# A change to a kernel

A Trainium2 kernel in raw Bass for eight cores. Each change is traced through the code before it is run; then its result is given, and at the end why.

## The inputs

From the reference program:

~~~python
D_MODEL = 1024
BATCH = 1
SEQ = 2048
DEPTH = 1
CHUNK = 64
Q_BLOCK = 128
CONV_WIDTH = 31
D_CONV = D_MODEL // 2
N_HEADS = 4
HEAD_DIM = 64
V_DIM = 2 * HEAD_DIM
D_ATTN = N_HEADS * V_DIM
D_QK = N_HEADS * 2 * HEAD_DIM
N_BRANCH = 2
EPS = 1e-6
IN_GROUPS = (2 * D_CONV, D_CONV, D_QK, D_QK, D_ATTN, D_ATTN, N_BRANCH * D_MODEL)
D_IN = 2 * D_CONV + D_CONV + 2 * D_QK + 2 * D_ATTN + N_BRANCH * D_MODEL
kernel_name = "hybrid_conformer_conv_diff_attn_gated_block"
_drawn_inputs = setup_inputs
def setup_inputs(seed: int = 0) -> dict:
    key = jax.random.key(seed)
    ks = jax.random.split(key, 17)
    n = jax.random.normal
    L = DEPTH
    return {
        "x": n(ks[0], (BATCH, SEQ, D_MODEL), jnp.float32),
        "w_in": n(ks[1], (L, D_MODEL, D_IN), jnp.float32) * D_MODEL ** -0.5,
        "conv_w": n(ks[2], (L, CONV_WIDTH, D_CONV), jnp.float32) * CONV_WIDTH ** -0.5,
        "conv_b": n(ks[3], (L, D_CONV), jnp.float32) * 0.01,
        "conv_ln_g": 1.0 + 0.05 * n(ks[4], (L, D_CONV), jnp.float32),
        "conv_ln_b": 0.01 * n(ks[5], (L, D_CONV), jnp.float32),
        "w_conv_proj": n(ks[6], (L, D_CONV, D_MODEL), jnp.float32) * D_CONV ** -0.5,
        "lambda_q1": 0.1 * n(ks[7], (L, HEAD_DIM), jnp.float32),
        "lambda_k1": 0.1 * n(ks[8], (L, HEAD_DIM), jnp.float32),
        "lambda_q2": 0.1 * n(ks[9], (L, HEAD_DIM), jnp.float32),
        "lambda_k2": 0.1 * n(ks[10], (L, HEAD_DIM), jnp.float32),
        "subln_g": 1.0 + 0.05 * n(ks[11], (L, V_DIM), jnp.float32),
        "w_attn_proj": n(ks[12], (L, D_ATTN, D_MODEL), jnp.float32) * D_ATTN ** -0.5,
        "w_out": n(ks[13], (L, D_MODEL, D_MODEL), jnp.float32) * D_MODEL ** -0.5,
        "norm_pre_g": 1.0 + 0.05 * n(ks[14], (L, D_MODEL), jnp.float32),
        "norm_post_g": 1.0 + 0.05 * n(ks[15], (L, D_MODEL), jnp.float32),
    }
def setup_inputs(seed=0):
    import zlib
    import numpy as np
    out = dict(_drawn_inputs(seed))
    spreads = {}
    factors = {'conv_b': 7.372,
     'conv_ln_b': 8.0,
     'lambda_k1': 21.696,
     'lambda_q2': 21.562,
     'lambda_k2': 40.224,
     'lambda_q1': 8.0}
    for name, (base, spread) in spreads.items():
        noise = np.random.default_rng([zlib.crc32(name.encode()), seed]).standard_normal(out[name].shape)
        drawn = base * np.exp(spread * noise) if base else spread * noise
        out[name] = __import__('jax').numpy.asarray(drawn.astype(out[name].dtype))
    for name, factor in factors.items():
        out[name] = (out[name] * factor).astype(out[name].dtype)
    return out
~~~

## The kernel

This version passes the check below. Parts that the changes do not touch are left out, as marked.

~~~python
import numpy as np
import concourse.bass as bass
from concourse import mybir
F32 = mybir.dt.float32
F32R = mybir.dt.float32r
ALU = mybir.AluOpType
ACT = mybir.ActivationFunctionType
CORES = 8
P = 128
SEQ = 2048
D_MODEL = 1024
D_CONV = 512
# ... lines 13 to 23 left out
KD = D_MODEL // P
CT = D_CONV // P
# ... lines 26 to 28 left out
OWN_T = OWN * SEG
# ... lines 30 to 33 left out
A_IN, B_IN, KEY, VALUE, Z_CONV, QUERY, Z_ATTN, GATE0, GATE1, GATE2, GATE3, CONV_OUT = range(12)
GROUPS = 12
CHUNKS = 4
CHUNK_COLS = 1024
LATE_CHUNKS = 4 + KD
GROUP_COLUMN = {A_IN: 0, B_IN: 512, Z_CONV: 1024, QUERY: 1536, KEY: 2048, VALUE: 2560, Z_ATTN: 3072,
                GATE0: 3584, GATE1: 4096, GATE2: 4608, GATE3: 5120}
STREAM = (A_IN, Z_CONV, QUERY, Z_ATTN, GATE0, GATE1, GATE2, GATE3, CONV_OUT)
# ... lines 42 to 56 left out
SMALL = CT * (TAPS + 3) + 2
# ... lines 58 to 81 left out
def middle_jobs():
# ... lines 83 to 90 left out
    jobs = [("zc", c) for c in range(CT)] + tokens(0) + [("q", c) for c in range(CT)]
# ... lines 92 to 134 left out
LAST_JOB = {A_IN: ("a", 3), B_IN: ("b", 3), Z_CONV: ("zc", 3), QUERY: ("q", CT - 1), Z_ATTN: ("za", 1),
            GATE0: ("g0", 1), GATE1: ("g1", 1), GATE2: ("g2", 1), GATE3: ("g3", 1)}
# ... lines 137 to 160 left out
def program(nc, ctx, dram):
# ... lines 162 to 172 left out
    taps = small[:, 0:CT * TAPS].rearrange("p (c t) -> p c t", c=CT)
    conv_bias, ln_gain, ln_bias = (small[:, CT * (TAPS + n):CT * (TAPS + n + 1)] for n in range(3))
# ... lines 175 to 207 left out
    own_hi = fixed("own_hi", [P, KD, OWN_T], F32R)
    own_lo = fixed("own_lo", [P, KD, OWN_T], F32R)
# ... lines 210 to 212 left out
    x_parts = mem.at("x_parts", ro, [P, X_SLOTS, 2, KD, P], F32R)
    x_raw = [mem.at(f"x_raw{u}", ro + 8 * KB * u + 4 * KB, [P, KD, P]) for u in range(X_SLOTS)]
# ... lines 215 to 226 left out
    kv_hi = [mem.at(f"kv_hi{n}", r0 + 32 * KB * n, [P, KD, BANK], F32R) for n in range(2)]
    kv_lo = [mem.at(f"kv_lo{n}", r0 + 32 * KB * n + 16 * KB, [P, KD, BANK], F32R) for n in range(2)]
    kv_raw = [mem.at(f"kv_raw{n}", r0 + 32 * KB * n + 16 * KB, [P, KD, BANK]) for n in range(2)]
# ... lines 230 to 240 left out
    own_all = mem.at("own_all", values_at, [P, KD * (OWN_T + 1)])
    norm_g, own_first = own_all[:, 0:KD], own_all[:, 0:KD + OWN_T]
    own_raw = own_all[:, KD:].rearrange("p (k n) -> p k n", k=KD)
    squared_at = values_at + 4 * KD * (OWN_T + 1)
# ... lines 245 to 254 left out
    conv_in = fixed("conv_in", [P, CT, OWN_T])
    ln_rows = mem.at("ln_rows", values_at + 16 * KB, [P, OWN, D_CONV])
    conv_out_at = place[0]
    conv_out = fixed("conv_out", [P, CT, OWN * P])
    conv_lo = mem.at("conv_lo", conv_out_at, [P, CT, OWN * P], F32R)
    z_conv_at = place[0]
    z_conv = fixed("z_conv", [P, CT, OWN * P])
    conv_hi = mem.at("conv_hi", z_conv_at, [P, CT, OWN * P], F32R)
# ... lines 263 to 269 left out
        half = 8 * KB * (s % 2)
# ... lines 271 to 275 left out
    late_hi = [mem.at(f"late_hi{n}", at[0], [P, D_MODEL], F32R) for n, at in enumerate(late_at)]
    late_lo = [mem.at(f"late_lo{n}", at[1], [P, D_MODEL], F32R) for n, at in enumerate(late_at)]
    late_raw = [mem.at(f"late_raw{n}", at[1], [P, D_MODEL]) for n, at in enumerate(late_at)]
    attn_hi = mem.at("attn_hi", ro + 16 * KB, [P, OWN, CT, P], F32R)
    attn_lo = mem.at("attn_lo", ro + 20 * KB, [P, OWN, CT, P], F32R)
    mixed_at = [q_parts_at, values_at + 24 * KB]
    mixed = [mem.at(f"mixed{i}", at, [P, D_MODEL]) for i, at in enumerate(mixed_at)]
    gate_back = mem.at("gate_back", distance_at, [P, OWN, D_MODEL])
    conv_back = mem.at("conv_back", r0 + 32 * KB, [P, OWN, D_MODEL])
    x_own = mem.at("x_own", values_at, [P, OWN, D_MODEL])
    post_g = mem.at("post_g", q_raw_at, [P, D_MODEL])
    mixed_parts_at = [r0 + 48 * KB, values_at + 8 * KB]
    mixed_hi = [mem.at(f"mixed_hi{i}", at, [P, KD, P], F32R) for i, at in enumerate(mixed_parts_at)]
    mixed_lo = [mem.at(f"mixed_lo{i}", at + 4 * KB, [P, KD, P], F32R) for i, at in enumerate(mixed_parts_at)]
    gained = mem.at("gained", values_at + 16 * KB, [P, OWN, D_MODEL])
    squares = mem.at("squares", r0 + 16 * KB, [P, OWN, 2, BANK])
    banks = ctx.enter_context(nc.psum_tensor("banks", [P, BANKS, BANK], F32))
    def sem(name):
        return ctx.enter_context(nc.semaphore(name))
    filled = [sem(f"filled{b}") for b in range(BANKS)]
    drained = [sem(f"drained{b}") for b in range(BANKS)]
# ... lines 297 to 303 stand in the diff
    w_hi_ready, w_lo_ready, w_used = sem("w_hi_ready"), sem("w_lo_ready"), sem("w_used")
    b_loaded = [sem(f"b_loaded{j}") for j in range(CHUNKS)]
    b_hi_ready, b_lo_ready = sem("b_hi_ready"), sem("b_lo_ready")
    kv_loaded = [[sem(f"kv_loaded{n}{j}") for j in range(CHUNKS)] for n in range(2)]
    kv_hi_ready = [sem(f"kv_hi_ready{n}") for n in range(2)]
    kv_lo_ready = [sem(f"kv_lo_ready{n}") for n in range(2)]
    rows_loaded = [sem("rows_loaded_early"), sem("rows_loaded_late0"), sem("rows_loaded_late1")]
    own_mean_ready, own_rstd_ready, diag_ready = sem("own_mean_ready"), sem("own_rstd_ready"), sem("diag_ready")
    ssq_ready, mean_sq_ready = sem("ssq_ready"), sem("mean_sq_ready")
    rstd_ready, value_scale_ready = sem("rstd_ready"), sem("value_scale_ready")
    b_sigmoid, conv_in_ready, conv_step, z_silu = sem("b_sigmoid"), sem("conv_in_ready"), sem("conv_step"), sem("z_silu")
    ln_step, ln_var_ready, ln_rstd_ready = sem("ln_step"), sem("ln_var_ready"), sem("ln_rstd_ready")
    conv_act, conv_hi_ready, conv_lo_ready = sem("conv_act"), sem("conv_hi_ready"), sem("conv_lo_ready")
    sub_gain_set, attn_gate_set = sem("sub_gain_set"), sem("attn_gate_set")
    gate_spilled = [sem(f"gate_spilled{n}") for n in range(4)]
    gate_c_loaded, conv_spilled = sem("gate_c_loaded"), sem("conv_spilled")
    lam_step, lam_exp = sem("lam_step"), sem("lam_exp")
    x_loaded = [sem(f"x_loaded{u}") for u in range(X_SLOTS)]
    rstd_stored, rstd_loaded = sem("rstd_stored"), sem("rstd_loaded")
    kt_hi_ready, kt_lo_ready = sem("kt_hi_ready"), sem("kt_lo_ready")
    x_hi_ready, x_lo_ready = sem("x_hi_ready"), sem("x_lo_ready")
# ... lines 325 to 343 left out
    def wait_filled(engine, job):
        b, count = PLACE[job]
        engine.wait_ge(filled[b], count)
    def wait_drained(engine, job):
        b, count = PLACE[job]
        engine.wait_ge(drained[b], count)
    def drains(job):
        return drained[PLACE[job][0]]
    def wait_late_split(engine, chunk):
        engine.wait_ge(late_lo_ready, chunk + 1)
    def wait_used(engine, n):
        group, j = STREAM[n // CHUNKS], n % CHUNKS
        if j == CHUNKS - 1:
            wait_filled(engine, LAST_JOB[group])
        else:
            engine.wait_ge(w_used, (CHUNKS - 1) * (n // CHUNKS) + j + 1)
    def x_high(t):
        return x_parts[:, SLOT[t], 0, :, :]
    def x_low(t):
        return x_parts[:, SLOT[t], 1, :, :]
    def wait_x(engine, ready, t):
        engine.wait_ge(ready, LOAD_ORDER.index(t) + 1)
    def column_turn(g, h):
        return N_HEADS * (g - 1) + h
    def group_columns(g):
# ... lines 369 to 374 stand in the diff
        return 0 if t < EARLY_ROWS else 1 + (t - EARLY_ROWS) % 2
    def rows_tile(t):
        return rows_early if t < EARLY_ROWS else rows_late[(t - EARLY_ROWS) % 2]
    block = ctx.enter_context(nc.Block())
    @block.sync
    def _(sp):
        def load_halves(j):
            for half in range(2):
                part = slice(half * BANK, (half + 1) * BANK)
                sp.dma_start(w_raw[j][:, part], dram["w_early"][CHUNKS * A_IN + j, :, part])\
                    .then_inc((half_loaded[j], w_loaded[j])[half], 16)
        def load_constants():
            sp.dma_start(small_all[:, :], dram["small"]).then_inc(const_loaded, 16)
            wait_filled(sp, ("b", CT - 1))
            sp.dma_start(lam_in[:, :, :].rearrange("p n d -> p (n d)"), dram["lambdas"]).then_inc(lam_loaded, 16)
        def load_stream(group, chunks=range(CHUNKS)):
            for j in chunks:
                n = stream_at(group, j)
                if n >= RING:
                    wait_used(sp, ring_before(n))
                sp.dma_start(w_raw[ring_slot(n)][:, :], dram["w_early"][CHUNKS * group + j, :, :])\
                    .then_inc(w_loaded[ring_slot(n)], 16)
# ... lines 397 to 412 left out
        def load_rows(t):
            if t == 0:
                sp.wait_ge(summed_step, 2 * CHUNKS - 1)
                sp.wait_ge(own_lo_ready, KD)
            elif t < EARLY_ROWS:
                sp.wait_ge(ssq_ready, t)
            elif t < EARLY_ROWS + 2:
                wait_filled(sp, ("yc", OWN - 1, 1))
            else:
                sp.wait_ge(ssq_ready, t - 1)
            sp.dma_start(rows_tile(t)[:, :], dram["x_rows"][t, :, :]).then_inc(rows_loaded[rows_slot(t)], 16)
# ... lines 424 to 436 left out
        for j in range(CHUNKS):
            load_halves(j)
        for j in range(CHUNKS):
            load_b(j)
        load_stream(Z_CONV)
        load_x(0)
        for j in range(CHUNKS):
            load_kv(0, j)
        load_rows(0)
        for j in range(CHUNKS):
            load_kv(1, j)
        load_constants()
        load_x(1)
        load_rows(1)
        load_stream(QUERY)
        load_rows(2)
        load_x(2)
        load_rows(3)
        load_stream(Z_ATTN)
        load_rows(4)
# ... lines 457 to 468 stand in the diff
        spill_gates(2)
        load_stream(CONV_OUT, (1,))
        load_x(7)
        for t in (4, 5, 6):
            load_x(t)
        load_stream(CONV_OUT, (2, 3))
        spill_gates(3)
        load_x(10)
        sp.wait_ge(ssq_ready, EARLY_ROWS)
        for n in range(2):
            sp.wait_ge(gate_spilled[n], 16)
            if n == 0:
                sp.wait_ge(gate_spilled[3], 16)
            sp.dma_start(gate_c[:, :, n * BANK:(n + 1) * BANK], dram["gate_spill"][n]).then_inc(gate_c_loaded, 16)
        turn_rstd(1)
        load_x(11)
        load_rows(8)
        load_rows(9)
        for i in range(OWN):
            for half in range(2):
# ... lines 489 to 491 left out
        load_rows(10)
        load_x(9)
        load_rows(11)
        load_x(14)
        load_rows(12)
        load_x(15)
        turn_rstd(2)
        for t in (13, 14, 15):
            load_rows(t)
# ... lines 501 to 547 left out
            wait_drained(sp, job)
        for n in range(2):
            sp.wait_ge(gate_spilled[2 + n], 16)
        wait_filled(sp, ("p_t", STEPS - 2, key_blocks(STEPS - 2) - 1))
        sp.wait_ge(conv_spilled, 16)
        load_back(0)
        for n in range(LATE_CHUNKS - 2, LATE_CHUNKS):
            load_late(n)
        load_back(1)
        wait_filled(sp, ("pv", STEPS - 1))
        sp.dma_start(x_own[:, :, :], dram["own_rows"].rearrange("i p d -> p i d")).then_inc(x_own_loaded, 16)
        for i in range(OWN):
            for half in range(2):
                sp.wait_ge(y_ready, 2 * i + half + 1)
                cols = slice(half * BANK, (half + 1) * BANK)
                sp.dma_start(dram["y"][i, :, cols], gained[:, i, cols]).then_inc(y_stored, 16)
        sp.wait_ge(y_stored, 16 * OWN * 2)
    @block.scalar
    def _(act):
        def split_own(k):
            act.wait_ge(own_loaded[k], 16)
# ... lines 569 to 574 stand in the diff
                .then_inc(squared_ready, 1)
        def split_half(j, half):
            part = slice(half * BANK, (half + 1) * BANK)
            act.wait_ge((half_loaded[j], w_loaded[j])[half], 16)
            nc.scalar.copy(w_hi[j][:, part], w_raw[j][:, part]).then_inc((half_hi_ready, w_hi_ready)[half], 1)
        def split_w(group, chunks=range(CHUNKS)):
            for j in chunks:
                n = stream_at(group, j)
                slot = ring_slot(n)
                act.wait_ge(w_loaded[slot], 16 * ring_turn(n))
                nc.scalar.copy(w_hi[slot][:, :], w_raw[slot][:, :]).then_inc(w_hi_ready, 1)
        def split_b(j):
            act.wait_ge(b_loaded[j], 16)
            nc.scalar.copy(b_hi[j][:, :], b_raw[j][:, :]).then_inc(b_hi_ready, 1)
        def split_kv(n, j):
            act.wait_ge(kv_loaded[n][j], 16)
            for k in (2 * j, 2 * j + 1):
                nc.scalar.activation(kv_hi[n][:, k, :], kv_raw[n][:, k, :], ACT.Copy, scale=norm_g[:, k:k + 1])\
                    .then_inc(kv_hi_ready[n], 1)
        def split_x(t):
            act.wait_ge(x_loaded[SLOT[t]], 16 * turn_in_slot(t))
            nc.scalar.copy(x_high(t), x_raw[SLOT[t]][:, :, :]).then_inc(x_hi_ready, 1)
        def measure(t):
            turn = t + 1 if t < EARLY_ROWS else (t - EARLY_ROWS) // 2 + 1
            act.wait_ge(rows_loaded[rows_slot(t)], 16 * turn)
            nc.scalar.activation(rows_tile(t)[:, :], rows_tile(t)[:, :], ACT.Square, accum_out=ssq[:, t:t + 1])\
                .then_inc(ssq_ready, 1)
# ... lines 602 to 612 left out
        def conv_swish():
            act.wait_ge(const_loaded, 16)
            for i in range(OWN):
                job = ("conv_back", i)
                wait_filled(act, job)
                for c in range(CT):
# ... lines 619 to 635 left out
            n = column_turn(g, h)
            wait_drained(act, ("kt", g, h))
            for m in range(MAPS):
                rows = slice(m * HEAD_DIM, (m + 1) * HEAD_DIM)
                nc.scalar.copy(keys[rows, h, m, group_columns(g)], k_rows[rows, n % 2, :]).then_inc(kt_hi_ready, 1)
        def turn_norms(g):
            wait_filled(act, ("r_t", g))
            if g == 1:
                act.wait_ge(q_scaled, N_HEADS)
            else:
                act.wait_ge(rstd_stored, 16 * (g - 1))
            nc.scalar.copy(rstd_turned[0:GROUP, :], bank(("r_t", g))[0:GROUP, 0:P]).then_inc(drains(("r_t", g)), 1)
        def split_query():
            act.wait_ge(q_scaled, N_HEADS)
            wait_filled(act, ("v", 11))
            nc.scalar.copy(q_hi[:, :, :], q_raw[:, :, :]).then_inc(q_hi_ready, 1)
        act.dma_start(own_first, dram["own_first"]).then_inc(own_loaded[0], 16)
        act.dma_start(own_raw[:, 1, :], dram["own_cols"][:, 1, :]).then_inc(own_loaded[1], 16)
        act.wait_ge(const_set, 1)
        nc.scalar.activation(coef[:, 0, :], ones[:, 0:2], ACT.Copy)
        for k in range(2, KD):
# ... lines 657 to 663 stand in the diff
        split_b(0)
        split_b(1)
        square_own(2)
        split_b(2)
        split_b(3)
        square_own(3)
        split_w(Z_CONV, (0,))
        wait_filled(act, ("rstd",))
        nc.scalar.copy(rstd_cols[:, :], bank(("rstd",))[:, 0:OWN_T]).then_inc(drains(("rstd",)), 1)
        split_w(Z_CONV, (1, 2, 3))
        split_x(0)
        split_kv(0, 0)
        split_kv(0, 1)
        split_kv(0, 2)
        split_kv(0, 3)
        sigmoid_b(0)
        measure(0)
        split_kv(1, 0)
        sigmoid_b(1)
        split_kv(1, 1)
        sigmoid_b(2)
        split_kv(1, 2)
        split_kv(1, 3)
        sigmoid_b(3)
        measure(1)
        for c in range(CT):
            wait_drained(act, ("zc", c))
        nc.scalar.activation(z_conv[:, :, :], z_conv[:, :, :], ACT.Silu).then_inc(z_silu, 1)
        scale_keys(0)
        split_w(QUERY, (0, 1))
        act.wait_ge(lam_step, 2)
# ... lines 695 to 704 stand in the diff
        for h in range(N_HEADS):
            wait_filled(act, ("q", h))
            nc.scalar.activation(q_raw[:, h, :], bank(("q", h))[:, 0:OWN * P], ACT.Copy, scale=Q_SCALE / slope(h))\
                .then_inc(drains(("q", h)), 1)
        split_w(Z_ATTN, (2, 3))
        measure(4)
# ... lines 711 to 731 stand in the diff
        split_w(CONV_OUT, (0,))
        gates_out(3)
        split_w(CONV_OUT, (1,))
        split_x(7)
        split_x(4)
        scale_keys(2)
        split_x(5)
        split_x(6)
        split_w(CONV_OUT, (2,))
        split_keys(2)
        turn_norms(1)
        split_w(CONV_OUT, (3,))
        scale_keys(3)
        split_keys(3)
        split_columns(1, 0)
        split_columns(1, 1)
        conv_swish()
        nc.scalar.activation(coef[:, 0, :], ones[:, 0:2], ACT.Exp)
        act.wait_ge(conv_act, 1)
        nc.scalar.copy(conv_hi[:, :, :], conv_out[:, :, :]).then_inc(conv_hi_ready, 1)
# ... lines 752 to 755 left out
        measure(8)
        measure(9)
        split_x(8)
        measure(10)
        split_x(9)
        measure(11)
        split_x(14)
        measure(12)
        split_x(15)
        turn_norms(2)
        measure(13)
        split_columns(2, 0)
        measure(14)
        split_columns(2, 1)
        measure(15)
# ... lines 771 to 842 left out
        for half in range(2):
            square_rows(1, half)
    @block.gpsimd
    def _(pool):
# ... lines 847 to 858 left out
        for j in range(HALO_TILES):
            nc.gpsimd.tensor_scalar(diag[0:HALO_ROWS, j, :], ident[0:HALO_ROWS, 0:HALO_ROWS],
                                    halo_rstd[0:HALO_ROWS, j:j + 1], 1.0, ALU.mult, ALU.mult).then_inc(diag_ready, 1)
# ... lines 862 to 864 left out
        nc.gpsimd.tensor_scalar(sub_gain[:, :], sub_gain[:, :], 1.0 - LAMBDA_INIT, 1.0, ALU.mult, ALU.mult)\
            .then_inc(sub_gain_set, 1)
        def make_rstd(t):
            pool.wait_ge(ssq_ready, t + 1)
            nc.gpsimd.tensor_scalar(mean_sq[:, t:t + 1], ssq[:, t:t + 1], 1.0 / D_MODEL, EPS, ALU.mult, ALU.add)\
# ... lines 870 to 876 left out
            nc.gpsimd.tensor_scalar(value_scale[:, t:t + 1], rstd[:, t:t + 1], lam[:, 8:9], 1.0, ALU.mult, ALU.mult)\
# ... lines 878 to 888 left out
        nc.gpsimd.tensor_tensor(rows, rows, sub_gain[:, :].unsqueeze(1).broadcast_to([P, OWN * N_HEADS, P]),
                                ALU.mult).then_inc(attn_gate_set, 1)
# ... lines 891 to 896 left out
        def make_out_rstd(s):
# ... lines 898 to 900 left out
            nc.gpsimd.tensor_scalar(o_eps[:, s:s + 1], row_sum[:, s, 0:1], row_sum[:, s, 0:1], lam[:, 9:10],
                                    ALU.mult, ALU.mult).then_inc(o_step, 1)
            pool.wait_ge(o_step, 2 * s + 1)
            nc.gpsimd.tensor_scalar(o_var[:, s:s + 1], o_ssq[:, s:s + 1], 1.0 / P, o_eps[:, s:s + 1],
                                    ALU.mult, ALU.add).then_inc(o_step, 1)
            pool.wait_ge(o_step, 2 * (s + 1))
            nc.gpsimd.tensor_tensor(o_rstd[:, s:s + 1], o_var[:, s:s + 1], minus_half[:, 0:1], ALU.pow)\
                .then_inc(o_rstd_ready, 1)
        for s in range(2, STEPS):
            if s >= 3:
                make_out_rstd(s - 3)
        make_out_rstd(STEPS - 3)
        make_out_rstd(STEPS - 2)
        make_out_rstd(STEPS - 1)
        for i in range(OWN):
            pool.wait_ge(out_step, i + 1)
            nc.gpsimd.tensor_tensor(out_rstd[:, i:i + 1], out_var[:, i:i + 1], minus_half[:, 0:1], ALU.pow)\
                .then_inc(out_rstd_ready, 1)
    @block.vector
    def _(dve):
        def subtract_high(out, raw, high, signal):
            nc.vector.tensor_tensor(out, raw, high.bitcast(F32), ALU.subtract).then_inc(signal, 1)
        def split_w(group, chunks=range(CHUNKS)):
            for j in chunks:
                n = stream_at(group, j)
                dve.wait_ge(w_hi_ready, n + 1)
# ... lines 927 to 933 stand in the diff
        def add_squares(j):
            dve.wait_ge(squared_ready, j + 1)
            pair = squared[j % 2]
            if j == 0:
                nc.vector.tensor_tensor(summed[:, 0:OWN_T], pair[:, 0, :], pair[:, 1, :], ALU.add).then_inc(summed_step, 1)
                return
            nc.vector.tensor_tensor(pair[:, 0, :], pair[:, 0, :], pair[:, 1, :], ALU.add).then_inc(summed_step, 1)
            dve.wait_ge(summed_step, 2 * j)
            nc.vector.tensor_tensor(summed[:, 0:OWN_T], summed[:, 0:OWN_T], pair[:, 0, :], ALU.add)\
                .then_inc(summed_step, 1)
        def split_b(j):
            dve.wait_ge(b_hi_ready, j + 1)
            subtract_high(b_lo[j][:, :], b_raw[j][:, :], b_hi[j][:, :], b_lo_ready)
        def split_kv(n, j):
            for k in (2 * j, 2 * j + 1):
                dve.wait_ge(kv_hi_ready[n], k + 1)
                nc.vector.scalar_tensor_tensor(out=kv_lo[n][:, k, :], in0=kv_raw[n][:, k, :], scalar=norm_g[:, k:k + 1],
                                               in1=kv_hi[n][:, k, :].bitcast(F32), op0=ALU.mult, op1=ALU.subtract)\
                    .then_inc(kv_lo_ready[n], 1)
        def split_x(t):
            wait_x(dve, x_hi_ready, t)
            subtract_high(x_low(t), x_raw[SLOT[t]][:, :, :], x_high(t), x_lo_ready)
        def drain_a(c):
            wait_filled(dve, ("a", c))
            nc.vector.tensor_tensor(conv_in[:, c, :], bank(("a", c))[:, 0:OWN_T], rstd_cols[:, :], ALU.mult)\
                .then_inc(drains(("a", c)), 1)
        def drain_b(c):
# ... lines 961 to 963 left out
            nc.vector.tensor_tensor(b_rows[:, c % 2, :], bank(("b", c))[:, 0:OWN_T], rstd_cols[:, :], ALU.mult)\
                .then_inc(drains(("b", c)), 1)
        def gate_in(c):
            dve.wait_ge(b_sigmoid, c + 1)
            wait_drained(dve, ("a", c))
            nc.vector.tensor_tensor(conv_in[:, c, :], conv_in[:, c, :], b_rows[:, c % 2, :], ALU.mult)\
                .then_inc(conv_in_ready, 1)
        def drain_z(c):
# ... lines 972 to 974 left out
            nc.vector.tensor_tensor(z_conv[:, c, :].rearrange("p (i n) -> p i n", i=OWN),
                                    bank(job)[:, 0:OWN * P].rearrange("p (i n) -> p i n", i=OWN), cols, ALU.mult)\
                .then_inc(drains(job), 1)
        def conv_taps(first, end):
            for tap in range(first, end):
                for c in range(CT):
                    src = conv_in[:, c, :].rearrange("p (i n) -> p i n", i=OWN)[:, :, tap:tap + P]
                    dst = conv_out[:, c, :].rearrange("p (i n) -> p i n", i=OWN)
                    if tap == 0:
                        dve.wait_ge(conv_in_ready, c + 1)
                        nc.vector.tensor_scalar(dst, src, taps[:, c, 0:1], conv_bias[:, c:c + 1], ALU.mult, ALU.add)\
                            .then_inc(conv_step, 1)
                        continue
                    dve.wait_ge(conv_step, CT * (tap - 1) + c + 1)
                    nc.vector.scalar_tensor_tensor(out=dst, in0=src, scalar=taps[:, c, tap:tap + 1], in1=dst,
                                                   op0=ALU.mult, op1=ALU.add).then_inc(conv_step, 1)
        def scale_values(t):
# ... lines 992 to 997 left out
            nc.vector.tensor_scalar(values[:, t, :], bank(("v", t)), value_scale[:, t:t + 1], None, ALU.mult)\
# ... lines 999 to 1008 left out
        def layer_rows(i):
            job = ("conv_t", i)
            dve.wait_ge(ln_rstd_ready, i + 1)
            nc.vector.tensor_scalar(ln_rows[:, i, :], bank(job), ln_moments[:, i, 0:1], ln_rstd[:, i:i + 1],
                                    ALU.subtract, ALU.mult).then_inc(drains(job), 1)
        def gate_conv(i, half):
# ... lines 1015 to 1018 left out
            nc.vector.tensor_tensor(gate_c[:, i, cols], bank(job), gate_c[:, i, cols], ALU.mult)\
# ... lines 1020 to 1030 left out
        def scale_columns(g, h):
# ... lines 1032 to 1038 left out
            nc.vector.tensor_tensor(k_rows[:, n % 2, :], bank(job), rstd_all[:, :], ALU.mult).then_inc(drains(job), 1)
# ... lines 1040 to 1048 left out
        def scale_query(h):
# ... lines 1050 to 1052 left out
            nc.vector.tensor_tensor(rows, rows, cols, ALU.mult).then_inc(q_scaled, 1)
# ... lines 1054 to 1069 left out
        def negate_max(s):
            for m in range(MAPS):
                wait_drained(dve, ("s", s, key_blocks(s) // PAIR - 1, m))
            nc.vector.tensor_scalar(neg_max[:, s % 2, :], row_max[:, s % 2, key_blocks(s) // PAIR - 1, :],
                                    -slope(step_head(s)), None, ALU.mult).then_inc(max_ready, 1)
# ... lines 1075 to 1077 left out
        def set_coefficient(s):
            dve.wait_ge(coef_step, 2 * s + 1)
            nc.vector.tensor_scalar(coef[:, s, 1:2], row_sum[:, s, 0:1], coef[:, s, 0:1], neg_lambda,
                                    ALU.mult, ALU.mult).then_inc(coef_step, 1)
        def subtract_maps(s):
# ... lines 1083 to 1085 left out
            for b in range(key_blocks(s) // PAIR):
                part = slice(b * PAIR * BANK, (b + 1) * PAIR * BANK)
                nc.vector.scalar_tensor_tensor(out=probs[s][:, part], in0=scores[:, s % 2, 1, part],
                                               scalar=coef[:, s, 1:2], in1=scores[:, s % 2, 0, part],
                                               op0=ALU.mult, op1=ALU.add).then_inc(probs_ready, 1)
        def gate_out(s):
# ... lines 1092 to 1094 left out
            nc.vector.scalar_tensor_tensor(out=attn_gate[:, i, cols], in0=bank(job)[:, 0:P], scalar=o_rstd[:, s:s + 1],
                                           in1=attn_gate[:, i, cols], op0=ALU.mult, op1=ALU.mult)\
# ... lines 1097 to 1108 left out
        def mix(i, half):
# ... lines 1110 to 1112 left out
            nc.vector.tensor_tensor(mixed[i][:, cols], bank(job), gate_back[:, i, cols], ALU.mult)\
# ... lines 1114 to 1117 left out
        def apply_gain(i, half):
# ... lines 1119 to 1121 left out
            nc.vector.tensor_tensor(gained[:, i, cols], bank(job), post_g[:, cols], ALU.mult)\
                .then_inc(gained_ready, 1)
        def finish_rows(i):
# ... lines 1125 to 1129 left out
            nc.vector.tensor_scalar(out_var[:, i:i + 1], out_ssq[:, i, 1:2], out_sum[:, i:i + 1], 1.0 / D_MODEL,
                                    ALU.add, ALU.mult).then_inc(out_step, 1)
            apply_gain(i, 1)
            dve.wait_ge(out_rstd_ready, i + 1)
            for half in range(2):
                cols = slice(half * BANK, (half + 1) * BANK)
                dve.wait_ge(gained_ready, 2 * i + half + 1)
                nc.vector.scalar_tensor_tensor(out=gained[:, i, cols], in0=gained[:, i, cols],
                                               scalar=out_rstd[:, i:i + 1], in1=x_own[:, i, cols],
                                               op0=ALU.mult, op1=ALU.add).then_inc(y_ready, 1)
        def set_distance(b):
# ... lines 1141 to 1146 left out
            nc.vector.tensor_scalar(masks[:, :], part, position[:, 1:2], MASKED, ALU.is_ge, ALU.mult)\
# ... lines 1148 to 1151 left out
            nc.vector.scalar_tensor_tensor(out=part, in0=part, scalar=-1.0, in1=part, op0=ALU.mult, op1=ALU.min)\
# ... lines 1153 to 1161 left out
        for j in range(CHUNKS):
            split_own(2 * j)
            split_own(2 * j + 1)
# ... lines 1165 to 1175 left out
        nc.vector.tensor_scalar(halo_mean[0:HALO_ROWS, :], sums[0:HALO_ROWS, 0:HALO_TILES], 1.0 / D_MODEL, EPS,
                                ALU.mult, ALU.add).then_inc(own_mean_ready, 1)
        done = nc.vector.tensor_scalar(own_mean[:, :], sums[:, HALO_TILES:HALO_TILES + OWN], 1.0 / D_MODEL, EPS,
                                       ALU.mult, ALU.add)
# ... lines 1180 to 1185 left out
        for c in range(CT):
# ... lines 1187 to 1205 left out
        for c in range(CT):
            drain_z(c)
        neg_lambda = lam[:, 5:6]
        dve.wait_ge(const_loaded, 16)
        conv_taps(0, 2)
        dve.wait_ge(lam_loaded, 16)
        for j in range(2):
            nc.vector.tensor_tensor_reduce(out=lam_prod[:, j, :], in0=lam_in[:, 2 * j, :], in1=lam_in[:, 2 * j + 1, :],
                                           scale=1.0, scalar=0.0, op0=ALU.mult, op1=ALU.add,
                                           accum_out=lam[:, j:j + 1]).then_inc(lam_step, 1)
        split_w(QUERY, (0, 1))
        dve.wait_ge(lam_exp, 2)
        nc.vector.tensor_tensor(lam[:, 4:5], lam[:, 3:4], lam[:, 2:3], ALU.subtract).then_inc(lam_step, 1)
        dve.wait_ge(lam_step, 3)
        nc.vector.tensor_scalar(lam[:, 5:6], lam[:, 4:5], -LAMBDA_INIT, None, ALU.add).then_inc(lam_step, 1)
        dve.wait_ge(lam_step, 4)
        nc.vector.tensor_scalar(lam[:, 6:7], lam[:, 5:6], -1.0, 1.0, ALU.mult, ALU.max).then_inc(lam_step, 1)
        dve.wait_ge(lam_step, 5)
        nc.vector.tensor_tensor(lam[:, 7:8], lam[:, 6:7], lam[:, 5:6], ALU.max).then_inc(lam_step, 1)
        dve.wait_ge(lam_step, 6)
        nc.vector.reciprocal(lam[:, 8:9], lam[:, 7:8]).then_inc(lam_step, 1)
        dve.wait_ge(lam_step, 7)
        nc.vector.tensor_scalar(lam[:, 9:10], lam[:, 8:9], lam[:, 8:9], EPS, ALU.mult, ALU.mult).then_inc(lam_step, 1)
        dve.wait_ge(lam_step, 8)
# ... lines 1230 to 1237 stand in the diff
        split_w(Z_ATTN, (0, 1))
        conv_taps(9, 10)
        split_w(Z_ATTN, (2, 3))
        conv_taps(10, 12)
        split_w(GATE0, (0,))
        conv_taps(12, 13)
        scale_values(1)
        split_keys(1)
        split_w(GATE0, (1,))
        split_x(3)
        split_w(GATE0, (2,))
        conv_taps(13, 15)
        split_w(GATE0, (3,))
        split_w(GATE1, (0,))
        conv_taps(15, 17)
        split_w(GATE1, (1,))
        conv_taps(17, 18)
        split_w(GATE1, (2, 3))
        conv_taps(18, 19)
        split_w(GATE2, (0,))
        conv_taps(19, 20)
# ... lines 1259 to 1292 left out
        nc.vector.tensor_tensor(conv_out[:, :, :], conv_out[:, :, :], z_conv[:, :, :], ALU.mult)\
# ... lines 1294 to 1398 left out
    def _(pe):
# ... lines 1400 to 1404 left out
                pe.wait_ge(drained[b + 1], USED_BEFORE_SEAM[b + 1])
            if job[0] in ("p_t", "ya", "out") and b in (1, 3):
                wait_drained(pe, scores_of(STEPS - 1)[-2 if b == 1 else -1])
            return bank(job)
        def fills(last, job):
            last.then_inc(filled[PLACE[job][0]], 1)
        def three(out, high, low, w_high, w_low, first, last):
            for part, (a, w) in enumerate(((high, w_high), (low, w_high), (high, w_low))):
                done = nc.tensor.matmul(out, a, w, start=first and part == 0, stop=last and part == 2)
            return done
        def wait_w(group, j):
            pe.wait_ge(w_lo_ready, stream_at(group, j) + 1)
        def channels(slot, k, c):
            cols = slice((k % 2) * BANK + c * P, (k % 2) * BANK + (c + 1) * P)
            return w_hi[slot][:, cols], w_lo[slot][:, cols]
        pe.wait_ge(const_set, 1)
        for _ in range(IDLE_PRODUCTS):
            nc.tensor.matmul(banks[:, FIRST_FREE, 0:P], ones[:, :], ones[:, :], start=True, stop=True)
        outs = [claim(("a", c))[:, 0:OWN_T] for c in range(CT)]
        for j in range(CHUNKS):
# ... lines 1425 to 1431 stand in the diff
                else:
                    wait_w(A_IN, j)
                for c in range(CT):
                    wh, wl = channels(ring_slot(stream_at(A_IN, j)), k, c)
                    last = k == KD - 1 and part == 2
                    done = nc.tensor.matmul(outs[c], wl if part == 2 else wh,
                                            own_lo[:, k, :] if part == 1 else own_hi[:, k, :],
                                            start=k == 0 and part == 0, stop=last)
                    if last:
                        fills(done, ("a", c))
            if j < CHUNKS - 1:
                done.then_inc(w_used, 1)
        def sum_squares():
            out = claim(("ssq",))
            pe.wait_ge(const_set, 2)
            pe.wait_ge(summed_step, 2 * CHUNKS - 1)
            for j in range(HALO_TILES):
                nc.tensor.matmul(out[0:HALO_ROWS, j:j + 1], summed[:, j * HALO_ROWS:(j + 1) * HALO_ROWS], ones[:, 0:1],
                                 start=True, stop=True)
            for i in range(OWN):
                done = nc.tensor.matmul(out[:, HALO_TILES + i:HALO_TILES + i + 1], summed[:, own_cols(i)], ones[:, 0:1],
                                        start=True, stop=True)
            fills(done, ("ssq",))
        def spread_rstd():
            out = claim(("rstd",))
            pe.wait_ge(diag_ready, HALO_TILES)
            done = nc.tensor.matmul(out[:, 0:HALO_TILES * HALO_ROWS], ones[0:HALO_ROWS, :],
                                    diag[0:HALO_ROWS, :, :].rearrange("p j n -> p (j n)"), start=True, stop=True)
            fills(done, ("rstd",))
        def second_input(c, out, k_tiles):
            for k in k_tiles:
                pe.wait_ge(b_lo_ready, k // 2 + 1)
                cols = slice((k % 2) * BANK + c * P, (k % 2) * BANK + (c + 1) * P)
                done = three(out, b_hi[k // 2][:, cols], b_lo[k // 2][:, cols], own_hi[:, k, :], own_lo[:, k, :],
                             k == 0, k == KD - 1)
            if k_tiles[-1] == KD - 1:
                fills(done, ("b", c))
        outs = [claim(("b", c))[:, 0:OWN_T] for c in range(CT - 1)]
# ... lines 1470 to 1480 stand in the diff
            for j, source in enumerate(sources):
                done = nc.tensor.transpose(out[:, j * width:(j + 1) * width], source, ident[:, :])
            fills(done, job)
        def token_rows(kind, t):
            n = ("k", "v").index(kind)
            wait_x(pe, x_lo_ready, t)
            out = claim((kind, t))
            for k in range(KD):
                pe.wait_ge(kv_lo_ready[n], k + 1)
                done = three(out, x_high(t)[:, k, :], x_low(t)[:, k, :], kv_hi[n][:, k, :], kv_lo[n][:, k, :],
                             k == 0, k == KD - 1)
            fills(done, (kind, t))
        def turn_keys(t):
            wait_drained(pe, ("k", t))
            pe.wait_ge(const_set, 4)
            turn(("k_t", t), [k_rows[:, t % 2, h * P:(h + 1) * P] for h in range(N_HEADS)])
        def key_columns(g, h):
            for t in range(GROUP * g, GROUP * (g + 1)):
                wait_x(pe, x_lo_ready, t)
            out = claim(("kt", g, h))
            cols = slice(h * P, (h + 1) * P)
            slots = x_parts[:, :, :, :, :].rearrange("p (a b) y k n -> p a b y k n", b=2)
            picked = slice(0, 3, 2) if g == 2 else slice(0, 2)
            for k in range(KD):
                high, low = slots[:, picked, :, 0, k, :], slots[:, picked, :, 1, k, :]
                for part, (w, x) in enumerate(((kv_hi[0], high), (kv_hi[0], low), (kv_lo[0], high))):
                    done = nc.tensor.matmul(out.rearrange("p (a b n) -> p a b n", a=2, b=2), w[:, k, cols], x,
                                            start=k == 0 and part == 0, stop=k == KD - 1 and part == 2)
# ... lines 1509 to 1518 left out
        def own_channels(kind, group):
            outs = [claim((kind, c)) for c in range(CT)]
            for j in range(CHUNKS):
                wait_w(group, j)
                for c in range(CT):
                    for k in (2 * j, 2 * j + 1):
                        own = [part[:, k, :].rearrange("p (i n) -> p i n", i=OWN)[:, :, PAD:SEG]
                               for part in (own_hi, own_lo)]
                        done = three(outs[c][:, 0:OWN * P].rearrange("p (i n) -> p i n", i=OWN),
                                     *channels(ring_slot(stream_at(group, j)), k, c), *own, k == 0, k == KD - 1)
# ... lines 1529 to 1532 left out
        def own_rows(kind, group):
            outs = [claim((kind, i)) for i in range(OWN)]
            for j in range(CHUNKS):
                wait_w(group, j)
                slot = ring_slot(stream_at(group, j))
                for i in range(OWN):
                    for k in (2 * j, 2 * j + 1):
                        cols = slice((k % 2) * BANK, (k % 2 + 1) * BANK)
                        done = three(outs[i], own_hi[:, k, own_cols(i)], own_lo[:, k, own_cols(i)],
                                     w_hi[slot][:, cols], w_lo[slot][:, cols], k == 0, k == KD - 1)
# ... lines 1543 to 1546 left out
        def conv_out_rows():
            pe.wait_ge(conv_lo_ready, 1)
            for i in range(OWN):
                for half in range(2):
                    out = claim(("yc", i, half))
                    for c in range(CT):
# ... lines 1553 to 1556 left out
                        done = three(out, conv_hi[:, c, own], conv_lo[:, c, own], w_hi[slot][:, cols],
                                     w_lo[slot][:, cols], c == 0, c == CT - 1)
# ... lines 1559 to 1561 left out
        own_channels("q", QUERY)
        tokens(1)
        own_rows("za", Z_ATTN)
        own_rows("g0", GATE0)
        own_rows("g1", GATE1)
# ... lines 1567 to 1571 left out
        pe.wait_ge(conv_step, TAPS * CT)
        for i in range(OWN):
            turn(("conv_t", i), [conv_out[:, c, i * P:(i + 1) * P] for c in range(CT)])
        key_columns(1, 0)
        key_columns(1, 1)
        for i in range(OWN):
            wait_drained(pe, ("conv_t", i))
            turn(("conv_back", i), [ln_rows[:, i, c * P:(c + 1) * P] for c in range(CT)])
# ... lines 1580 to 1640 left out
        def project_mixed(i, half, k_tiles):
            job = ("out", i, half)
            out = claim(job) if k_tiles[0] == 0 else bank(job)
            for k in k_tiles:
# ... lines 1645 to 1647 left out
                done = three(out, mixed_hi[i][:, k, :], mixed_lo[i][:, k, :], *late(CHUNKS + k, half),
                             k == 0, k == KD - 1)
            if k_tiles[-1] == KD - 1:
# ... lines 1651 to 1676 left out
        project_mixed(0, 0, range(KD))
# ... lines 1678 to 1681 left out
        project_mixed(0, 1, range(2, KD // 2))
        turn_mixed(1)
        project_mixed(0, 1, range(KD // 2, KD))
        for half in range(2):
            project_mixed(1, half, range(KD))
def kernel(x, w_in, conv_w, conv_b, conv_ln_g, conv_ln_b, w_conv_proj, lambda_q1, lambda_k1, lambda_q2,
# ... lines 1688 to 1703 left out
    shared = {
# ... lines 1705 to 1707 left out
        "x_cols": np.ascontiguousarray(rows.reshape(TILES, P, KD, P).transpose(0, 3, 2, 1)).reshape(TILES, P, D_MODEL),
# ... lines 1709 to 1712 left out
    taps = np.ascontiguousarray(conv_w[0].T.reshape(CT, P, TAPS).transpose(1, 0, 2)).reshape(P, CT * TAPS)
    padded = np.concatenate([np.zeros((PAD, D_MODEL), rows.dtype), rows])
    in_maps = []
    for core in range(CORES):
# ... lines 1717 to 1720 left out
        own_cols = np.ascontiguousarray(own.reshape(OWN_T, KD, P).transpose(2, 1, 0))
# ... lines 1722 to 1740 left out
~~~

## The check

Each version is built for the chip and then run in the instruction-level simulator with its race detector on. The run must end, and the outputs must be finite and agree with the reference within bounds. A version can fail by a data race, a semaphore race, a deadlock, NaN or inf, wrong values, a read of memory that it has not written, or a refusal by the build. The simulator fills memory that was never written with NaN and refuses most reads of bytes that still belong to an earlier tile.

## Change 1, to the kernel above

~~~diff
--- before.py
+++ after.py
@@ -297,7 +297,7 @@
     lam_loaded = sem("lam_loaded")
     const_loaded, const_set, masks_step = sem("const_loaded"), sem("const_set"), sem("masks_step")
     own_loaded = [sem(f"own_loaded{k}") for k in range(KD)]
-    own_hi_ready, own_lo_ready = sem("own_hi_ready"), sem("own_lo_ready")
+    first_hi_ready, own_hi_ready, own_lo_ready = sem("first_hi_ready"), sem("own_hi_ready"), sem("own_lo_ready")
     squared_ready, summed_step = sem("squared_ready"), sem("summed_step")
     half_loaded, half_hi_ready = [sem(f"half_loaded{j}") for j in range(CHUNKS)], sem("half_hi_ready")
     w_loaded = [sem(f"w_loaded{u}") for u in range(RING)]
@@ -369,6 +369,11 @@
         return slice(GROUP * P * g, GROUP * P * (g + 1))
     def spread_turn(s):
         return 16 * 4 * MAPS * (s // 2 + 1)
+    def wait_own_high(engine, k):
+        if k < 2:
+            engine.wait_ge(first_hi_ready, k + 1)
+        else:
+            engine.wait_ge(own_hi_ready, k - 1)
     def own_cols(i):
         return slice(i * SEG + PAD, (i + 1) * SEG)
     def rows_slot(t):
@@ -457,12 +462,14 @@
         load_stream(GATE0, (0,))
         load_rows(5)
         load_x(3)
-        load_stream(GATE0, (1, 2, 3))
-        load_stream(GATE1)
+        load_stream(GATE0, (1,))
         load_rows(6)
+        load_stream(GATE0, (2, 3))
+        load_stream(GATE1, (0,))
+        load_rows(7)
+        load_stream(GATE1, (1, 2, 3))
         spill_gates(0)
         load_stream(GATE2)
-        load_rows(7)
         spill_gates(1)
         load_stream(GATE3)
         load_stream(CONV_OUT, (0,))
@@ -569,6 +576,8 @@
             nc.scalar.activation(own_hi[:, k, :], own_raw[:, k, :], ACT.Copy, scale=norm_g[:, k:k + 1])\
                 .then_inc(own_hi_ready, 1)
         def square_own(j):
+            for k in (2 * j, 2 * j + 1):
+                act.wait_ge(own_loaded[k], 16)
             if j >= 2:
                 act.wait_ge(summed_step, 2 * (j - 2) + 1)
             nc.scalar.activation(squared[j % 2][:, :, :], own_raw[:, 2 * j:2 * j + 2, :], ACT.Square)\
@@ -657,7 +666,8 @@
             act.dma_start(own_raw[:, k, :], dram["own_cols"][:, k, :]).then_inc(own_loaded[k], 16)
         for j in range(CHUNKS):
             for half in range(2):
-                split_own(2 * j + half)
+                if j >= 1:
+                    split_own(2 * j + half)
                 split_half(j, half)
             if j < 2:
                 square_own(j)
@@ -695,10 +705,10 @@
         for j in range(2):
             nc.scalar.activation(lam[:, 2 + j:3 + j], lam[:, j:j + 1], ACT.Exp).then_inc(lam_exp, 1)
         split_keys(0)
+        split_w(QUERY, (2, 3))
         split_x(1)
         measure(2)
         act.wait_ge(own_rstd_ready, 2)
-        split_w(QUERY, (2, 3))
         split_x(2)
         measure(3)
         split_w(Z_ATTN, (0, 1))
@@ -711,21 +721,22 @@
         scale_keys(1)
         split_w(GATE0, (0,))
         split_keys(1)
+        measure(5)
         split_w(GATE0, (1,))
         split_x(3)
-        measure(5)
         split_w(GATE0, (2,))
         for i in range(OWN):
             project_out(("za", i), i, attn_gate[:, i, :], ACT.Silu)
+        measure(6)
         split_w(GATE0, (3,))
         split_w(GATE1, (0, 1))
         gates_out(0)
-        split_w(GATE1, (2, 3))
-        measure(6)
+        split_w(GATE1, (2,))
+        measure(7)
+        split_w(GATE1, (3,))
         split_w(GATE2, (0, 1))
         gates_out(1)
         split_w(GATE2, (2, 3))
-        measure(7)
         split_w(GATE3, (0, 1))
         gates_out(2)
         split_w(GATE3, (2, 3))
@@ -927,7 +938,11 @@
                 slot = ring_slot(n)
                 subtract_high(w_lo[slot][:, :], w_raw[slot][:, :], w_hi[slot][:, :], w_lo_ready)
         def split_own(k):
-            dve.wait_ge(own_hi_ready, k + 1)
+            if k < 2:
+                dve.wait_ge(own_loaded[k], 16)
+                nc.vector.tensor_scalar(own_hi[:, k, :], own_raw[:, k, :], norm_g[:, k:k + 1], None, ALU.mult)\
+                    .then_inc(first_hi_ready, 1)
+            wait_own_high(dve, k)
             nc.vector.scalar_tensor_tensor(out=own_lo[:, k, :], in0=own_raw[:, k, :], scalar=norm_g[:, k:k + 1],
                                            in1=own_hi[:, k, :].bitcast(F32), op0=ALU.mult, op1=ALU.subtract)\
                 .then_inc(own_lo_ready, 1)
@@ -1230,8 +1245,8 @@
         nc.vector.tensor_scalar(lam[:, 9:10], lam[:, 9:10], 1e-30, None, ALU.max).then_inc(lam_step, 1)
         scale_values(0)
         split_keys(0)
+        split_w(QUERY, (2, 3))
         split_x(1)
-        split_w(QUERY, (2, 3))
         conv_taps(2, 6)
         split_x(2)
         conv_taps(6, 9)
@@ -1425,7 +1440,7 @@
             first, second = 2 * j, 2 * j + 1
             for k, part in ((first, 0), (first, 1), (second, 0), (second, 1), (first, 2), (second, 2)):
                 if part == 0:
-                    pe.wait_ge(own_hi_ready, k + 1)
+                    wait_own_high(pe, k)
                     pe.wait_ge((half_hi_ready, w_hi_ready)[k % 2], j + 1)
                 elif part == 1:
                     pe.wait_ge(own_lo_ready, k + 1)
@@ -1470,11 +1485,9 @@
         for j in range(CHUNKS):
             if j == CHUNKS - 1:
                 sum_squares()
-            for c in range(2):
+            for c in range(CT - 1):
                 second_input(c, outs[c], (2 * j, 2 * j + 1))
-        second_input(2, outs[2], range(KD // 2))
         spread_rstd()
-        second_input(2, outs[2], range(KD // 2, KD))
         second_input(3, claim(("b", 3))[:, 0:OWN_T], range(KD))
         def turn(job, sources, width=P):
             out = claim(job)
~~~

### Trace

1. Hunks in the diff's order.
 - Semaphores: adds `first_hi_ready`.
 - Helper: `wait_own_high(engine, k)` selects `first_hi_ready >= k+1` for k<2, else `own_hi_ready >= k-1`.
 - SP: `load_rows(6)` and `load_rows(7)` move up among the GATE0 and GATE1 loads.
 - ACT `square_own`: waits for `own_loaded[2j]` and `own_loaded[2j+1]`.
 - ACT start: `split_own` only for j>=1, so k=2..7.
 - ACT middle: `split_w(QUERY, (2, 3))` moves before `split_x(1)`; measures 5, 6 and 7 move up.
 - DVE `split_own`: writes `own_hi[:, 0..1, :]` itself.
 - DVE middle: QUERY (2,3) moves before `split_x(1)`.
 - PE input A: waits through `wait_own_high`.
 - PE input B: c=0..2 run in the j loop; `spread_rstd` follows all of c=2.

2. Semaphore arithmetic. DVE k=0 and k=1 bring `first_hi_ready` to 1 and 2. ACT splits k=2,3,...,7, bringing `own_hi_ready` to 1,2,...,6. The waits ask for 1 at k=2, 3 at k=4 and 6 at k=7. Each semaphore has one engine incrementing it in program order, so no wait can be met by a different increment. Any other use of `own_hi_ready` in left-out lines cannot be seen.

3. Who writes `own_hi[:, 0:2, :]` before it is read? DVE waits for `own_loaded[k]`, issues `tensor_scalar(own_hi..., norm_g[:, k:k + 1], None, ALU.mult)`, then `wait_own_high(dve, k)` precedes the `scalar_tensor_tensor` that reads it. That matters, since the Trainium skill's VectorE page says that the drain between operations does not make a same-engine read after a write safe. The semaphore wait closes it. PE waits on the same semaphore at part 0, so later own-channel products on PE also follow it.

4. Is the new operation legal and numerically equivalent? Its form matches `tensor_scalar(values..., value_scale..., None, ALU.mult)`. The output is F32R in SBUF, and DVE already writes F32R through `subtract_high`. The pointer scalar is `[P, 1]`. The low part is raw*gain minus the stored high part, so a different rounding of the high part on DVE would be taken up by the low part. Values stay in agreement.

5. Did removing `split_own(0)` and `split_own(1)` from ACT lose waits? They carried `own_loaded[0]`, which also covers `norm_g`, and `own_loaded[1]`. ACT now runs `split_half(0,0)`, `split_half(0,1)`, then `square_own(0)`, which waits for both. Only afterwards does `split_own(2)` read `norm_g[:, 2:3]` and wait for `own_loaded[2]`. For `square_own(1)`, k=2,3 are waited for twice, harmlessly. For j=2 and 3 the loads were already waited for in `split_own(4..7)`. On DVE, k=0 waits for `own_loaded[0]` before k=1 reads the gain column.

6. Could `own_raw` be overwritten while still read? `load_rows(0)` waits for `own_lo_ready >= KD` and `summed_step >= 7`. Each low write comes after the high read of the same k, on DVE or through `own_hi_ready` from ACT. The squares are covered by `summed_step`. The new DVE reads are inside that chain.

7. QUERY order. ACT now does `split_keys(0)`, QUERY chunks 2,3 (n=10,11), `split_x(1)`. DVE does `split_keys(0)`, waits for `w_hi_ready` 11 and 12, then splits x 1. Both engines use one order. SP loads x 1, then rows 1, then all of QUERY. Rows 1 need only `measure(0)`, long before on ACT, and `load_rows(2)` comes after QUERY, so QUERY chunks do not wait on `measure(2)`. `own_rstd_ready` is still waited for before the query and gate projections on ACT.

8. Rows 5 and 6. `load_rows(8)` and later use the late slots and the gate reload waits for `ssq_ready` at `EARLY_ROWS`, consistent with 8 early tiles; the constant itself is left out. SP: GATE0(0), rows 5 (wait ssq>=5), x 3, GATE0(1), rows 6 (wait ssq>=6). ACT: `measure(4)` earlier, then GATE0(0), `split_keys(1)`, `measure(5)`, GATE0(1), x 3. Can `measure(5)` need something SP issues after rows 6? Its rows are loaded earlier, GATE0(0) earlier, and `split_keys(1)` belongs to tokens(1). DVE also runs `split_keys(1)` ahead of GATE0(1), so PE must fill it without that chunk. No cycle.

9. Rows 7. SP: GATE0(2,3), GATE1(0), then rows 7 waiting for ssq>=7. ACT reaches `measure(6)` after GATE0(2) and the two za projections. PE fills za from Z_ATTN chunks, all loaded before rows 5. GATE0(2) is loaded before the wait. The ring wait of GATE1(0) can at worst need use of GATE0(0) if the ring had four slots; that needs GATE0(0) split and za filled, both before `measure(6)` on ACT. After `measure(6)` SP issues rows 7 and GATE1(1..3). ACT then takes GATE0(3), GATE1(0,1), `gates_out(0)`, GATE1(2), and `measure(7)`. Everything is supplied.

10. Row buffer reuse: rows 6 and 7 overwrite `rows_early` only after `ssq_ready` 6 and 7, that is, after the Square on the former tile finished. `rows_loaded[0]` reaches 16*7 and 16*8 in single steps, because each later load waits for the earlier measure. Pool's `make_rstd(t)` waits for `ssq_ready >= t+1`; the measures keep the order 0 to 7, and they only come earlier. Spills follow GATE1 as before.

11. PE input B. `outs` already claims three tiles, b0 to b2, together. For j=0..3, c=0..2 gets k=(0,1),(2,3),(4,5),(6,7). Start is at k=0 and stop at k=7, in the order that accumulation needs. All three b tiles, up to 512 columns each, were claimed at once before as well. Could interleaving clear another group's bits? The Trainium skill's PSUM page says the first matmul clears its bank and quadrants only; each tile is a distinct `bank(job)` that is simultaneously claimed, so the groups do not share one.

12. Could moving `spread_rstd` after c=2 make a cycle? It waits for `diag_ready`, from Pool after `sum_squares`, and for its bank. `sum_squares` still comes at j=3 and waits for `summed_step >= 7`; ACT issues `square_own(3)` after `split_b(3)` without needing rstd. Behind `sum_squares`, completing b0, b1 and b2 needs only `b_lo_ready` up to 4. Drains needing `rstd_cols` come later, and `claim(("b", 3))` remains after `spread_rstd`. Filling b2 before rstd rather than after matters only if they share a bank; all of b2 was open while rstd was claimed, so they cannot share it. The counts per bank hold.

13. Weighing: no fault is found. The riskiest new access is the DVE read-back of its own `own_hi` columns, closed by `wait_own_high(dve, k)`; next is SP at `load_rows(7)`, closed by `measure(6)` preceding every ACT wait on later GATE1 chunks. The remaining doubt lies in left-out lines that may use `own_hi_ready` or the ring size. The forecast is that it should pass.

Verdict before the run: it passes the check (chance of passing: 90 in 100).

### Result

The version passed the check. It also gave the right result on a Trainium2 chip.

## Why change 1 passed

A near version failed with a data race:

~~~text
RaceCondition: Single-core race (core 0)
READ(own_all_133) without proper synchronization with prior op WRITE(own_all_133) that updates own_loaded0 to 16, but this READ only waited on own_loaded0 >= 0. The prior op is SDMA packets on HWDGE queue of Activation (qActDynamicHW) engines 0,1,2,3,4,5,6,7,8,9,10,11,12,13,14,15 (#0 on engine 0).
Prior Instruction I-534 : ACT DMACopy out=[dt.float32@own_all_133_set:[[2536, 128], [1, 324]]] in=[dt.float32@own_first_set:[[324, 128], [1, 324]]] queue=qActDynamicHW mode=Copy oob_is_err=True cce_op=AluOpType.bypass single_packet=False ant_dge_precooked=True  update:S[own_loaded0]+=16
[cut]
~~~

From that version to this one:

~~~diff
--- before.py
+++ after.py
@@ -577,4 +577,6 @@
                 .then_inc(own_hi_ready, 1)
         def square_own(j):
+            for k in (2 * j, 2 * j + 1):
+                act.wait_ge(own_loaded[k], 16)
             if j >= 2:
                 act.wait_ge(summed_step, 2 * (j - 2) + 1)
~~~

The riskiest place is `square_own(0)`, the first Scalar-engine read of `own_raw`. Before the change, `split_own(0)` and `split_own(1)` ran ahead of it on that engine and each waited with `act.wait_ge(own_loaded[k], 16)`. The change moves both to the Vector engine, whose own wait holds only that engine. On the Scalar engine, `split_half(0, 0)` and `split_half(0, 1)` wait only for weights. The added loop `for k in (2 * j, 2 * j + 1)` puts both waits back, for k=0 and k=1.

The near version lacks exactly that loop. Its message names I-534, the copy of `own_first` (324 columns: 8 of `norm_g` and 316 of rows) issued by the Scalar engine. It also names a read that waited only for `own_loaded0 >= 0`. The reader is cut off; likely it is the Square in `square_own(0)`. The copy was issued earlier by the same engine, but that does not order its data: the DMA skill page makes the full completion count of 16 the sign that the data has landed.

The later squares were covered already: `split_own(2)` to `split_own(7)` precede them and wait. The moved high parts are guarded by `first_hi_ready`.

The trace in hindsight. Step 5 decided it: it asked which waits left with the two splits and closed the matter with `square_own(0)`, "which waits for both".

Step 10 is false in "they only come earlier". `measure(2)` now stands after `split_w(QUERY, (2, 3))`, where before it stood ahead of it. The order 0 to 7 still holds, so nothing follows from it.

Step 13 picked the read-back of `own_hi` as the riskiest access; the near run broke at a read of `own_all` instead, which step 5 had closed.

Steps 8, 9 and 12 lean on left-out lines: `EARLY_ROWS`, the ring size, the key splits and the rstd chain. The pass settles for this version the doubts over other uses of `own_hi_ready` and over the ring.

To carry over. When work that carried a DMA wait moves to another engine, find the next reader of that buffer on the old engine and check that it still stands behind a wait for the full count, its own engine's or one passed on by another engine's semaphore, even if that engine issued the DMA.
